# A change to a kernel

A Trainium2 kernel in Tile for eight cores. Each change is traced through the code before it is run; then its result is given, and at the end why.

## The inputs

From the reference program:

~~~python
D_MODEL = 1024
BATCH = 1
SEQ = 512
DEPTH = 2
GRID_W = 64
CTX_LEN = 256
EPS = 1e-6
GDN_HEADS = 8
GDN_DK = 64
GDN_DV = 64
GDN_KEY_W = GDN_HEADS * GDN_DK
GDN_VAL_W = GDN_HEADS * GDN_DV
CONV_W = 2 * GDN_KEY_W + GDN_VAL_W
CONV_K = 5
CHUNK = 64
MLA_HEADS = 8
QK_NOPE = 64
QK_ROPE = 32
V_DIM = 64
Q_LORA = 256
KV_LORA = 128
ROPE_THETA = 10000.0
AXIS_DIM = QK_ROPE // 2
Q_BLOCK = 128
MIX_WIDTH = GDN_VAL_W + MLA_HEADS * V_DIM
FFN_HIDDEN = -(-8 * D_MODEL // (3 * 256)) * 256
IN_SPLITS = (CONV_W, GDN_VAL_W, 2 * GDN_HEADS, 2 * GDN_HEADS, Q_LORA, KV_LORA, QK_ROPE)
IN_COLS = sum(IN_SPLITS)
kernel_name = 'hybrid_gdn_mla_dit_block'
_drawn_inputs = setup_float32
def setup_float32(seed: int = 0) -> dict:
    key = jax.random.key(0)
    ks = jax.random.split(key, 24)
    f32 = jnp.float32
    def nrm(k, shape, fan_in, scale=1.0):
        return jax.random.normal(k, shape, f32) * (scale * fan_in ** -0.5)
    def gain(k, shape):
        return 1.0 + 0.02 * jax.random.normal(k, shape, f32)
    dt = jnp.exp(jax.random.uniform(ks[9], (DEPTH, 2, GDN_HEADS), f32, math.log(1e-3), math.log(1e-1)))
    return {
        'x': jax.random.normal(ks[0], (BATCH, SEQ, D_MODEL), f32),
        'c': jax.random.normal(ks[1], (BATCH, D_MODEL), f32),
        'ctx': jax.random.normal(ks[2], (BATCH, CTX_LEN, D_MODEL), f32),
        'c_ctx': jax.random.normal(ks[3], (D_MODEL,), f32),
        'w_mod': nrm(ks[4], (DEPTH, D_MODEL, 6 * D_MODEL), D_MODEL, 0.5),
        'b_mod': 0.02 * jax.random.normal(ks[5], (DEPTH, 6 * D_MODEL), f32),
        'norm1_g': gain(ks[6], (DEPTH, D_MODEL)),
        'norm2_g': gain(ks[7], (DEPTH, D_MODEL)),
        'w_in': nrm(ks[8], (DEPTH, D_MODEL, IN_COLS), D_MODEL),
        'conv_w': nrm(ks[10], (DEPTH, CONV_K, CONV_W), CONV_K),
        'a_log': jnp.log(jax.random.uniform(ks[11], (DEPTH, 2, GDN_HEADS), f32, 1.0, 16.0)),
        'dt_bias': dt + jnp.log(-jnp.expm1(-dt)),
        'gdn_norm_g': gain(ks[12], (DEPTH, GDN_DV)),
        'q_norm_g': gain(ks[13], (DEPTH, Q_LORA)),
        'w_uq': nrm(ks[14], (DEPTH, Q_LORA, MLA_HEADS * (QK_NOPE + QK_ROPE)), Q_LORA),
        'kv_norm_g': gain(ks[15], (DEPTH, KV_LORA)),
        'w_ukv': nrm(ks[16], (DEPTH, KV_LORA, MLA_HEADS * (QK_NOPE + V_DIM)), KV_LORA),
        'w_out': nrm(ks[17], (DEPTH, MIX_WIDTH, D_MODEL), MIX_WIDTH),
        'w_gate': nrm(ks[18], (DEPTH, D_MODEL, FFN_HIDDEN), D_MODEL),
        'w_up': nrm(ks[19], (DEPTH, D_MODEL, FFN_HIDDEN), D_MODEL),
        'w_down': nrm(ks[20], (DEPTH, FFN_HIDDEN, D_MODEL), FFN_HIDDEN),
        'final_norm_g': gain(ks[21], (D_MODEL,)),
    }
def setup_float32(seed=0):
    import zlib
    import numpy as np
    out = dict(_drawn_inputs(seed))
    spreads = {}
    factors = {'norm1_g': 8.0,
     'norm2_g': 6.546,
     'gdn_norm_g': 8.0,
     'q_norm_g': 8.0,
     'kv_norm_g': 8.0,
     'final_norm_g': 2.742}
    for name, (base, spread) in spreads.items():
        noise = np.random.default_rng([zlib.crc32(name.encode()), seed]).standard_normal(out[name].shape)
        drawn = base * np.exp(spread * noise) if base else spread * noise
        out[name] = __import__('jax').numpy.asarray(drawn.astype(out[name].dtype))
    for name, factor in factors.items():
        out[name] = (out[name] * factor).astype(out[name].dtype)
    return out
def setup_inputs():
    return {k: jnp.asarray(v).astype(jnp.bfloat16) for k, v in setup_float32(0).items()}
~~~

## The kernel

This version passes the check below. Parts that the changes do not touch are left out, as marked.

~~~python
import math
import numpy as np
import concourse.bass as bass
import concourse.kernels.custom_comms.mesh as mesh
import concourse.tile as tile
from concourse import mybir
ACT = mybir.ActivationFunctionType
OP = mybir.AluOpType
AX = mybir.AxisListType
F32 = mybir.dt.float32
BF = mybir.dt.bfloat16
HF = mybir.dt.float16
RG = [list(range(8))]
EPS = 1e-6
NT = 768
C = 64
NCH = 12
# ... lines 18 to 28 left out
def _tables():
# ... lines 30 to 32 left out
    ident = np.eye(128)
# ... lines 34 to 53 left out
    cs = np.concatenate([np.cos(an).T, np.sin(an).T], axis=0)
# ... lines 55 to 59 left out
def kernel(tc: tile.TileContext, ins: dict, outs: list) -> None:
    nc = tc.nc
    V, S, G, T = nc.vector, nc.scalar, nc.gpsimd, nc.tensor
    out = outs[0]
    t_f32, t_bf, t_cs, t_own = _tables()
    def bc(ap, shape):
        return ap.to_broadcast(shape)
    SYNC = mybir.DependencyInfo(mybir.DependencyClass.Sync, mybir.DependencyReason.DATA)
    NOSYNC = mybir.DependencyInfo(mybir.DependencyClass.NoSync, mybir.DependencyReason.DATA)
    def after(inst, prev, info=SYNC):
        tc.add_manual_dep(inst.ins, prev.ins.name, info, reason="order")
# ... lines 71 to 78 left out
    def act(dst, src, fn, **kw):
        i = S.activation(dst, src, fn, **kw)
        if fn in (ACT.Exp, ACT.Ln, ACT.Silu):
            if table["load"] is not None:
                after(i, table["load"], NOSYNC)
            table["used"].append(i)
        return i
    SILU, EXPLN = "silu_and_others", "natural_log_exp_and_others"
    with tc.sbuf_pool(name="w", bufs=1) as wp, tc.sbuf_pool(name="a", bufs=1) as ap_, tc.psum_pool(name="ps", bufs=1) as pp:
        def sb(name, shape, dt=None, bufs=1, pool=None, tag=None):
            dt = dt or (BF if pool is not None else HF)
            return (pool or ap_).tile(shape, dt, name=name, tag=tag or name, bufs=bufs)
        def pg_(name):
            return pp.tile([128, 512], F32, name=name, tag="g", bufs=4)
        def pm2(name):
            return pp.tile([128, 1024], F32, name=name, tag="m2", bufs=1)
        def pm1(name):
            return pp.tile([128, 512], F32, name=name, tag="m1", bufs=2)
        pid_s = nc.sync.partition_id()
# ... lines 98 to 102 left out
        wmA, wmB = {}, {}
        def load_sec(l, sec, issue):
            if sec < 2:
                if sec == 0:
                    wmA[l] = sb(f"wmA{l}", [128, 2, 8, 128], pool=wp, tag="wmA")
                dst = wmA[l][:, sec]
            else:
# ... lines 110 to 116 stand in the diff
        load_sec(0, 1, plain)
        vb = sb("vb", [96, 128], pool=wp)
        V.memset(vb[:], 0.0)
        xin = sb("xin", [96, 1024], pool=wp)
# ... lines 121 to 148 stand in the diff
            d, wi = W[l], ins["w_in"][l]
            d["qk"] = sb(f"wqk{l}", [128, 8, 128], pool=wp)
            d["zv"] = sb(f"wzv{l}", [128, 8, 128], pool=wp)
            for nm, o0, base in (("qk", 0, 0), ("qk", 64, 512), ("zv", 64, 1024), ("zv", 0, 1536)):
                issue(d[nm][:, :, o0:o0 + 64], kp(wi[:, bass.ds(pid_s * 64 + base, 64)]))
        def load_shared(l, issue):
            d, wi = W[l], ins["w_in"][l]
            d["ab"] = sb(f"wab{l}", [128, 8, 32], pool=wp)
            issue(d["ab"][:], kp(wi[:, 2048:2080]))
            d["m"] = sb(f"wm{l}", [128, 8, 448], pool=wp)
            issue(d["m"][:, :, 0:416], kp(wi[:, 2080:2496]))
        def load_mla(l, issue):
            d = W[l]
            d["uq"] = sb(f"wuq{l}", [128, 2, 128], pool=wp)
            issue(d["uq"][:, :, 0:96], kp(ins["w_uq"][l]))
            d["ukv"] = sb(f"wukv{l}", [128, 128], pool=wp)
            issue(d["ukv"][:], ins["w_ukv"][l])
        def rot(l, nm, lo):
            src = W[l][nm][:, :, lo:lo + 32].rearrange("p k (a h e) -> p k a h e", a=2, h=2)
            dst = W[l][nm][:, :, lo + 32:lo + 64].rearrange("p k (a h e) -> p k a h e", a=2, h=2)
# ... lines 169 to 171 left out
        def rot_m(l):
            rot(l, "m", 384)
        def rot_u(l):
            rot(l, "uq", 64)
        def load_out(l, issue):
            d = W[l]
            d["o"] = sb(f"wo{l}", [128, 8, 1024], pool=wp, tag="wo")
            for hq in range(2):
                for hf in range(2):
                    issue(d["o"][64 * hf:64 * hf + 64, 4 * hq:4 * hq + 4],
                          ins["w_out"][l, 512 * hf + 256 * hq:512 * hf + 256 * hq + 256, :].rearrange("(h p) n -> p h n", p=64))
        def load_ffn(l, issue):
            d = W[l]
            for nm, src in (("g", "w_gate"), ("u", "w_up")):
                d[nm] = sb(f"w{nm}{l}", [128, 8, 352], pool=wp, tag=f"w{nm}")
                for hk in range(2):
                    issue(d[nm][:, 4 * hk:4 * hk + 4], kp(ins[src][l, 512 * hk:512 * hk + 512, :]))
            d["d"] = sb(f"wd{l}", [128, 3, 1024], pool=wp, tag="wd")
            issue(d["d"][:, 0:2, :], kp(ins["w_down"][l, 0:256, :]))
            issue(d["d"][0:96, 2, :], ins["w_down"][l, 256:352, :])
        onesr = sb("onesr", [128, 128], pool=wp)
# ... lines 193 to 206 left out
        ident, same_b, strict_b, i2_b = cb[:, 0:128], cb[:, 128:256], cb[:, 256:320], cb[:, 320:384]
        levm = [cb[:, 384 + 64 * q_:448 + 64 * q_] for q_ in range(6)]
# ... lines 209 to 216 left out
        vec = sb("vec", [128, 96], F32, pool=wp)
# ... lines 218 to 223 left out
        mods = [{}, {}]
        def mod_stage(l, wt, s0, ns):
            mps = pm1("mps")
            for j in range(ns):
# ... lines 228 to 234 stand in the diff
            for j in range(ns):
                sec = s0 + j
                mv = allm[:, :, 2 * j:2 * j + 2]
# ... lines 238 to 264 stand in the diff
            T.matmul(xv[:, k, 0:96], xin[:, 128 * k:128 * k + 128], ident[0:96, 0:96], start=True, stop=True)
        xT = sb("xT", [128, 8, 96], F32)
        V.tensor_copy(xT[:], xv[:, :, 0:96])
# ... lines 268 to 294 stand in the diff
                for (o0, n, t), v, sem in zip(pieces, views, cc.sems):
                    cc.remote_dma_broadcast_einops(v, h[:, :, o0:o0 + n], remote_sem=sem, repeat="R p k t -> S p k R t")
                for (o0, n, t), sem in zip(pieces, cc.sems):
                    cc.wait_inc(sem, 16, acquire=[t[:]])
# ... lines 299 to 302 left out
        v1 = sb("v1", [128, 6, 128])
        V.memset(v1[:, :, 0:64], 1.0)
        Sst = sb("Sst", [128, NCH, 64])
# ... lines 306 to 311 left out
        def conv_diag(l):
            a = sb(f"dqk{l}", [128, 5, 128], pool=wp)
            b = sb(f"dv{l}", [128, 5, 64], pool=wp)
            for t in range(5):
                V.tensor_scalar(a[:, t, :], ident, vec[:, 60 + 5 * l + t:61 + 5 * l + t], None, op0=OP.mult)
                V.tensor_scalar(b[64:128, t, :], i2_b[64:128, :], vec[64:128, 70 + 5 * l + t:71 + 5 * l + t], None, op0=OP.mult)
            dqk.append(a)
            dv.append(b)
# ... lines 320 to 342 stand in the diff
            ops = pm2("ops")
            ov = ops[:, 0:512].rearrange("p (j t) -> p j t", t=128)
            if l == 0:
                rot_m(0)
# ... lines 347 to 380 left out
            lall = sb("lall", [128, 4, NT])
            lvx = lall[:, :, 0:512].rearrange("p j (r t) -> p j r t", t=64)
            lvc = lall[:, :, 512:768].rearrange("p j (r t) -> p j r t", t=32)
            with tc.collective(replica_groups=RG, shared_outs=[gr[:], lall[:]], sems=2) as cc:
                s0, s1 = cc.sems
                cc.remote_dma_broadcast_einops(gr[:], gts[:], remote_sem=s0, rearrange="R p S j -> S p R j")
                cc.remote_dma_broadcast_einops(lvx, lat[:, :, 0:64], remote_sem=s1, repeat="R p j t -> S p j R t")
                cc.remote_dma_broadcast_einops(lvc, lat[:, :, 64:96], remote_sem=s1, repeat="R p j t -> S p j R t")
                cc.wait_inc(s0, 16, acquire=[gr[:]])
                cc.wait_inc(s1, 32, acquire=[lall[:]])
            kT = lall[:, 3, :]
            ckv = lall[:, 2, :]
# ... lines 393 to 397 left out
            for o0, n, p0, hal in seg:
# ... lines 399 to 410 left out
                act(qks[:, o0:o0 + n], qkc[:, 0:n], ACT.Silu)
                vc = pg_("vc")
                for t in range(5):
                    T.matmul(vc[64:128, 0:n], dv[l][64:128, t, :], prev[64:128, p0 - 2 + t:p0 - 2 + t + n], start=t == 0, stop=t == 4)
# ... lines 415 to 430 stand in the diff
                sl = slice(o0, o0 + n)
                qsq = sb("qsq", [128, 512], BF, bufs=2)
                V.tensor_tensor(qsq[:, 0:n], qks[:, sl], qks[:, sl], op=OP.mult)
                qss = pg_("qss")
# ... lines 435 to 440 left out
            GB = sb("GB", [128, 2, NCH], F32)
            gv = gr[:].rearrange("p r (k d) -> p k r d", d=2)
            for d in range(2):
                V.tensor_copy(GB[64 * d:64 * d + 64, :, 0:8], gv[0:64, :, :, d])
# ... lines 445 to 450 stand in the diff
            gc_ = sb("gc_", [128, 5, NCH], F32)
            V.tensor_copy(gc_[:, 0, :], sp[:, 0:12])
            V.tensor_copy(gc_[:, 1, :], sp[:, 16:28])
            V.tensor_tensor(gc_[:, 3, :], gc_[:, 1, :], gc_[:, 0, :], op=OP.subtract)
# ... lines 455 to 457 left out
            def col(ap2, g):
                a, b = GRP[g]
                return bc(ap2[:, a:b].unsqueeze(2), B6)
            def msk(m):
                return bc(m.unsqueeze(1), B6)
            def v6(t):
                return t[:, 0:384].rearrange("p (c i) -> p c i", i=64)
            def fl(t):
# ... lines 466 to 486 stand in the diff
                kb = QK[64:128, 0, cl].rearrange("p (c i) -> p c i", i=64)
                qb = QK[64:128, 1, cl].rearrange("p (c i) -> p c i", i=64)
                vb_ = vs[64:128, cl].rearrange("p (c i) -> p c i", i=64)
                gb = pg_("gb")
                T.matmul(gb[:, 0:384], same_f, fl(gm[g]), start=True, stop=True)
                ers[g] = sb(f"er{g}", [128, 384])
                act(ers[g][:], gb[:, 0:384], ACT.Exp)
                X = sb(f"X{g}", B6, F32, tag=f"gm{g}")
                V.tensor_tensor(X[:], v6(gb), gmp[g][:], op=OP.subtract)
# ... lines 496 to 502 stand in the diff
                V.tensor_tensor(Nm[g][:], v6(gp), EN[g][:], op=OP.mult)
                R_[g] = g6("Rm", g, bufs=2)
# ... lines 505 to 514 stand in the diff
                kb = QK[64:128, 0, cl].rearrange("p (c i) -> p c i", i=64)
                qb = QK[64:128, 1, cl].rearrange("p (c i) -> p c i", i=64)
                vb_ = vs[64:128, cl].rearrange("p (c i) -> p c i", i=64)
                ktp = pg_("ktp")
# ... lines 519 to 526 left out
                S.copy(vt[g][:], v6(vtp))
                kqp = pg_("kqp")
                halves(lambda c, s: T.matmul(v6(kqp)[s, c, :], kb[:, c, :], qb[:, c, :], start=True, stop=True))
                PT[g] = g6("PT", g)
# ... lines 531 to 556 stand in the diff
                U[g] = g6("U", g)
                V.tensor_tensor(U[g][:], v6(up), col(GB[:, 1, :], g), op=OP.mult)
                wpp = pg_("wpp")
                halves(lambda c, s: T.matmul(v6(wpp)[s, c, :], R_[g][s, c, :], ke[g][s, c, :], start=True, stop=True))
                Wt[g] = g6("Wt", g)
                V.tensor_tensor(Wt[g][:], v6(wpp), col(GB[:, 1, :], g), op=OP.mult)
                mp = pg_("mp")
# ... lines 564 to 572 stand in the diff
                    c, cn = order[n][d], order[n + 1][d]
                    s = slice(64 * d, 64 * d + 64)
                    st = pg_("st")
# ... lines 576 to 591 stand in the diff
                for c in range(n // 64):
                    oo = op_[0:64, 64 * c:64 * c + 64]
                    T.matmul(oo, ck(U, al, c0 + c), ck(PT, al, c0 + c), start=True, stop=False)
                    T.matmul(oo, Sst[:, c0 + c, :], ck(Qt, al, c0 + c), start=False, stop=True)
                osq = sb("osq", [64, 512], BF)
                S.activation(osq[:, 0:n], op_[0:64, 0:n], ACT.Square)
                oss = pg_("oss")
                T.matmul(oss[0:64, 0:n], ones64[:], osq[:, 0:n], start=True, stop=True)
                ors = sb("ors", [64, 512], F32)
                rsqrt(ors[:, 0:n], oss[0:64, 0:n], 64)
# ... lines 602 to 690 stand in the diff
            if not last:
                hallx2 = sb("hallx", [128, 8, 512])
# ... lines 693 to 695 left out
                hallx2 = sb("hallx", [128, 8, 256])
# ... lines 697 to 699 left out
            for (o0, n), (_, _, hal) in zip(place, pieces):
                for ht in range(3):
                    m = 128 if ht < 2 else 96
                    pg = pg_("pg")
                    pu = pg if n == 256 else pg_("pu")
                    u0 = 256 if n == 256 else 0
                    for k in range(8):
                        T.matmul(pg[0:m, 0:n], w["g"][:, k, 128 * ht:128 * ht + m], hal[:, k, :], start=k == 0, stop=k == 7)
# ... lines 708 to 722 stand in the diff
                    for q_, (o0, n) in enumerate(place):
                        pd = pg_("pd")
                        for ht in range(3):
                            m = 128 if ht < 2 else 96
                            T.matmul(pd[:, 0:n], w["d"][0:m, ht, 128 * dt:128 * dt + 128], hh[0:m, ht, o0:o0 + n], start=ht == 0, stop=ht == 2)
                        dst = tok(fo, j, o0, n)
                        src = pd[:, 0:n].rearrange("p (s t) -> p s t", s=8)
                        gcol = md["g2"][:, dt, (1 if o0 == 512 else 0):(2 if o0 == 512 else 1)]
# ... lines 731 to 734 left out
                mesh.tile_mesh_einops_device(tc, fr[:, :, :, 0:nt], fo[:, :, :, 0:nt], rearrange="R p S k t -> S p R k t", replica_groups=RG)
                sm = pm1("sm")
                smv = sm[:, 0:192].rearrange("p (k t) -> p k t", t=96)[:, :, 0:nt]
# ... lines 738 to 754 stand in the diff
~~~

## The check

Each version is built for the chip and then run in the instruction-level simulator with its race detector on. The run must end, and the outputs must be finite and agree with the reference within bounds. A version can fail by a data race, a semaphore race, a deadlock, NaN or inf, wrong values, a read of memory that it has not written, or a refusal by the build. The simulator fills memory that was never written with NaN and refuses most reads of bytes that still belong to an earlier tile. Tile gives a tile its slot at its first write; tiles of one tag take their slots in the order in which the code first writes them, while other ready work may be reordered; a deadlock over slots is found when the kernel is built. The race detector takes semaphore waits and drains, with what follows from them, as order. Queue order serves between TensorE's matmuls and transposes, except in the row-tile case below; on another engine it does not order a compute instruction's write after an earlier compute instruction's read, whatever the distance. It also counts as data races, when nothing orders them, two engines on one PSUM bank and 32-partition quadrant, reads included; two matmuls from different row tiles of one tiling mode into one bank and quadrant; and two Pool instructions in which different Q7 cores both read or both write the same 16 partitions, the cores being counted from each operand's start partition. A wait on an engine's compute instruction covers its earlier compute instructions. Most reads of SBUF or PSUM bytes last written under another tensor's name are refused, padding included.

## Change 1, to the kernel above

~~~diff
--- before.py
+++ after.py
@@ -110,7 +110,7 @@
                 if sec == 2:
                     wmB[l] = sb(f"wmB{l}", [128, 4, 8, 128], pool=wp, tag="wmB")
                 dst = wmB[l][:, sec - 2]
-            issue(dst, ins["w_mod"][l][:, bass.ds(pid_s * 128 + 1024 * sec, 128)].rearrange("(k p) c -> p k c", p=128))
+            return issue(dst, ins["w_mod"][l][:, bass.ds(pid_s * 128 + 1024 * sec, 128)].rearrange("(k p) c -> p k c", p=128))
         def plain(dst, src):
             return nc.sync.dma_start(out=dst, in_=src)
         load_sec(0, 0, plain)
@@ -121,28 +121,32 @@
         q = nc.scalar
         q.dma_start(out=xin[0:64, :], in_=ins["x"][0, :, :])
         q.dma_start(out=xin[64:96, :], in_=ins["ctx"][0, :, :])
+        nc.sync.dma_start(out=vb[40:52, :], in_=ins["b_mod"].rearrange("l (s q) -> (l s) q", q=1024)[:, bass.ds(pid_s * 128, 128)])
+        cw = ins["conv_w"].rearrange("l t c -> (l t) c")
+        nc.sync.dma_start(out=vb[60:70, 0:64], in_=cw[:, bass.ds(pid_s * 64, 64)])
+        nc.sync.dma_start(out=vb[60:70, 64:128], in_=cw[:, bass.ds(pid_s * 64 + 512, 64)])
+        nc.sync.dma_start(out=vb[70:80, 64:128], in_=cw[:, bass.ds(pid_s * 64 + 1024, 64)])
+        q = nc.gpsimd
         q.dma_start(out=vb[0:16, :], in_=ins["norm1_g"].rearrange("l (k p) -> (l k) p", p=128))
-        nc.sync.dma_start(out=vb[40:52, :], in_=ins["b_mod"].rearrange("l (s q) -> (l s) q", q=1024)[:, bass.ds(pid_s * 128, 128)])
         q.dma_start(out=vb[16:32, :], in_=ins["norm2_g"].rearrange("l (k p) -> (l k) p", p=128))
         q.dma_start(out=vb[32:40, :], in_=ins["final_norm_g"].rearrange("(k p) -> k p", p=128))
         q.dma_start(out=vb[52:56, :], in_=ins["q_norm_g"].rearrange("l (k p) -> (l k) p", p=128))
         q.dma_start(out=vb[56:58, :], in_=ins["kv_norm_g"][:, :])
         q.dma_start(out=vb[58:60, 0:64], in_=ins["gdn_norm_g"][:, :])
-        cw = ins["conv_w"].rearrange("l t c -> (l t) c")
-        nc.sync.dma_start(out=vb[60:70, 0:64], in_=cw[:, bass.ds(pid_s * 64, 64)])
-        nc.sync.dma_start(out=vb[60:70, 64:128], in_=cw[:, bass.ds(pid_s * 64 + 512, 64)])
-        nc.sync.dma_start(out=vb[70:80, 64:128], in_=cw[:, bass.ds(pid_s * 64 + 1024, 64)])
         vrow = sb("vrow", [1, 64], pool=wp)
         q.dma_start(out=vrow[:, 0:32], in_=ins["a_log"].rearrange("l d h -> (l d h)").unsqueeze(0))
         q.dma_start(out=vrow[:, 32:64], in_=ins["dt_bias"].rearrange("l d h -> (l d h)").unsqueeze(0))
         W = [{}, {}]
-        pend = []
-        def bulk(dst, src):
-            i = nc.sync.dma_start(out=dst, in_=src)
-            if len(pend) >= 2:
-                after(i, pend[-2])
-            pend.append(i)
-            return i
+        def gated(first):
+            seen = [first]
+            def issue(dst, src):
+                i = nc.sync.dma_start(out=dst, in_=src)
+                after(i, seen[0] if len(seen) < 3 else seen[-2])
+                if len(seen) in (2,):
+                    after(i, seen[0])
+                seen.append(i)
+                return i
+            return issue
         def kp(a):
             return a.rearrange("(k p) c -> p k c", p=128)
         def load_head(l, issue):
@@ -228,7 +232,7 @@
                 for k in range(8):
                     T.matmul(mps[:, 2 * j:2 * j + 2], wt[:, j, k, :], scT[:, :, k], start=k == 0, stop=k == 7)
             mine = sb(f"mmine{l}{s0}", [128, 2 * ns], F32)
-            trig = V.tensor_tensor(mine[:].rearrange("p (j c) -> p j c", c=2), mps[:, 0:2 * ns].rearrange("p (j c) -> p j c", c=2),
+            V.tensor_tensor(mine[:].rearrange("p (j c) -> p j c", c=2), mps[:, 0:2 * ns].rearrange("p (j c) -> p j c", c=2),
                                    bc(vec[:, 40 + 6 * l + s0:40 + 6 * l + s0 + ns].unsqueeze(2), [128, ns, 2]), op=OP.add)
             allm = sb(f"mall{l}{s0}", [128, 8, 2 * ns], F32)
             mesh.tile_mesh_allgather_device(tc, allm[:], mine[:], "R p f -> S p R f", replica_groups=RG)
@@ -238,27 +242,24 @@
                 if sec in (1, 4):
                     nm, gcol = ("A1", 8 * l) if sec == 1 else ("A2", 16 + 8 * l)
                     A = sb(f"{nm}{l}", [128, 8, 2], F32)
-                    V.scalar_tensor_tensor(A[:], in0=mv, scalar=1.0, in1=bc(vec[:, gcol:gcol + 8].unsqueeze(2), [128, 8, 2]), op0=OP.add, op1=OP.mult)
+                    i = V.scalar_tensor_tensor(A[:], in0=mv, scalar=1.0, in1=bc(vec[:, gcol:gcol + 8].unsqueeze(2), [128, 8, 2]), op0=OP.add, op1=OP.mult)
                     mods[l][nm] = A
+                    ret = i
+                elif sec in (0, 3):
+                    B = sb(f"B{sec}{l}", [128, 8, 2])
+                    ret = V.tensor_copy(B[:], mv)
+                    mods[l]["sh1" if sec == 0 else "sh2"] = B
                 else:
-                    mods[l][{0: "sh1", 2: "g1", 3: "sh2", 5: "g2"}[sec]] = mv
-            return trig
-        trig = mod_stage(0, wmA[0], 0, 2)
-        def gated(first):
-            st = {"n": 0}
-            def issue(dst, src):
-                i = nc.sync.dma_start(out=dst, in_=src)
-                if st["n"] == 0:
-                    after(i, first)
-                st["n"] += 1
-                pend.append(i)
-                return i
-            return issue
-        load_head(0, gated(trig))
+                    mods[l]["g1" if sec == 2 else "g2"] = mv
+            return ret
+        load_shared(0, plain)
+        g0 = gated(mod_stage(0, wmA[0], 0, 2))
+        load_head(0, g0)
         cf = sb("cf", list(t_f32.shape), F32, pool=wp)
         same_f, ublk_f, u2_f, maskpos_f, i2_f = cf[:, 0:128], cf[:, 128:256], cf[:, 256:320], cf[:, 320:384], cf[:, 384:448]
         cs = sb("cs", [128, 512], F32, pool=wp)
         cso = sb("cso", [128, 96], F32, pool=wp)
+        g0(cso[64:128, :], nc.inline_tensor(t_own, name="tab_own")[:, bass.ds(pid_s * 96, 96)])
         xps = pm2("xps")
         xv = xps[:].rearrange("p (k t) -> p k t", t=128)
         for k in range(8):
@@ -268,27 +269,33 @@
         def rsqrt(dst, src, n, bias=0.0):
             act(dst, src, ACT.Ln, bias=epsb[0:n, :])
             act(dst, dst, ACT.Exp, scale=-0.5, bias=bias)
-        def norm_mod(A, B, nt, dst):
-            sq = sb("sq", [128, 8, 96], BF)
-            S.activation(sq[:, :, 0:nt], xT[:, :, 0:nt], ACT.Square)
-            ss = pm1("ss")
-            for k in range(8):
-                T.matmul(ss[:, 0:nt], onesr[:], sq[:, k, 0:nt], start=k == 0, stop=k == 7)
-            rs = sb("rs", [128, 96], F32)
-            rsqrt(rs[:, 0:nt], ss[:, 0:nt], 128)
-            hx = sb("hx", [128, 8, 96], F32)
-            parts = ([(64, 32, 1)] if nt == 96 else []) + [(0, 64, 0)]
-            for o0, n, c in parts:
-                sc = bc(A[:, :, c:c + 1], [128, 8, n]) if A is not None else bc(vec[:, 32:40].unsqueeze(2), [128, 8, n])
-                V.tensor_tensor(hx[:, :, o0:o0 + n], xT[:, :, o0:o0 + n], sc, op=OP.mult)
-            for o0, n, c in parts:
-                r_ = bc(rs[:, o0:o0 + n].unsqueeze(1), [128, 8, n])
-                if B is None:
-                    i = V.tensor_tensor(dst[:, :, o0:o0 + n], hx[:, :, o0:o0 + n], r_, op=OP.mult)
-                else:
-                    V.tensor_tensor(hx[:, :, o0:o0 + n], hx[:, :, o0:o0 + n], r_, op=OP.mult)
-                    i = V.tensor_tensor(dst[:, :, o0:o0 + n], hx[:, :, o0:o0 + n], bc(B[:, :, c:c + 1], [128, 8, n]), op=OP.add)
-            return i
+        def halves_of(nt):
+            return [(64, 32, 1), (0, 64, 0)] if nt == 96 else [(0, 32, 0), (32, 32, 0)]
+        class Norm:
+            def __init__(self, nt, A=None, B=None):
+                self.nt, self.A, self.B = nt, A, B
+                self.sq = sb("sq", [128, 8, 96], BF)
+                self.ss = pm2("ss")
+                self.hx = sb("hx", [128, 8, 96], F32)
+            def feed(self, lo, hi):
+                nt, ks = self.nt, slice(lo, hi)
+                S.activation(self.sq[:, ks, 0:nt], xT[:, ks, 0:nt], ACT.Square)
+                for k in range(lo, hi):
+                    T.matmul(self.ss[:, 0:nt], onesr[:], self.sq[:, k, 0:nt], start=k == 0, stop=k == 7)
+                for o0, n, c in ([(64, 32, 1)] if nt == 96 else []) + [(0, 64, 0)]:
+                    sc = self.A[:, ks, c:c + 1] if self.A is not None else vec[:, 32 + lo:32 + hi].unsqueeze(2)
+                    V.tensor_tensor(self.hx[:, ks, o0:o0 + n], xT[:, ks, o0:o0 + n], bc(sc, [128, hi - lo, n]), op=OP.mult)
+            def finish(self, dst):
+                nt = self.nt
+                rs = sb("rs", [128, 96], F32)
+                rsqrt(rs[:, 0:nt], self.ss[:, 0:nt], 128)
+                for o0, n, c in halves_of(nt):
+                    r_ = bc(rs[:, o0:o0 + n].unsqueeze(1), [128, 8, n])
+                    d = dst[:, :, o0:o0 + n]
+                    i = V.tensor_tensor(d, self.hx[:, :, o0:o0 + n], r_, op=OP.mult)
+                    if self.B is not None:
+                        i = V.tensor_tensor(d, d, bc(self.B[:, :, c:c + 1], [128, 8, n]), op=OP.add)
+                return i
         def gather_tokens(h, pieces):
             views = [t[:].rearrange("p k (r t) -> p k r t", t=n) for _, n, t in pieces]
             with tc.collective(replica_groups=RG, shared_outs=[t[:] for _, _, t in pieces], sems=len(pieces)) as cc:
@@ -320,23 +327,24 @@
         GRP = ((6, 12), (0, 6))
         B6 = [128, 6, 64]
         scale = 96.0 ** -0.5
-        def layer(l):
+        def layer(l, norm1):
             last = l == 1
             w = W[l]
             md = mods[l]
             nq = 512 if last else NT
             nt = 64 if last else 96
             h = sb("h", [128, 8, 96])
-            hi = norm_mod(md["A1"], md["sh1"], 96, h[:])
+            hi = norm1.finish(h[:])
             hallc = sb("hallc", [128, 8, 256])
             hallx = sb("hallx", [128, 8, 512])
             gather_tokens(h, [(64, 32, hallc), (0, 64, hallx)])
             if l == 0:
-                g0 = gated(hi)
-                load_shared(0, g0)
-                g0(cso[64:128, :], nc.inline_tensor(t_own, name="tab_own")[:, bass.ds(pid_s * 96, 96)])
-                g0(cf[:], nc.inline_tensor(t_f32, name="tab_f32")[:])
+                g1 = gated(hi)
+                g1(cf[:], nc.inline_tensor(t_f32, name="tab_f32")[:])
+                load_mla(0, g1)
+                g1(cs[64:128, :], nc.inline_tensor(t_cs, name="tab_cs")[:])
                 conv_diag(0)
+                conv_diag(1)
             ogt = pm1("ogt")
             for k in range(8):
                 T.matmul(ogt[0:96, 0:32], h[:, k, :], w["ab"][:, k, :], start=k == 0, stop=k == 7)
@@ -415,16 +423,83 @@
                 act(vs[64:128, o0:o0 + n], vc[64:128, 0:n], ACT.Silu)
             use_table(EXPLN)
             if l == 0:
-                g1 = gated(i)
-                load_mla(0, g1)
                 rot_u(0)
-                g1(cs[64:128, :], nc.inline_tensor(t_cs, name="tab_cs")[:])
+                g2 = gated(i)
                 for sec in range(2, 6):
-                    load_sec(0, sec, bulk)
-                load_out(0, bulk)
-                load_ffn(0, bulk)
-                load_sec(1, 0, bulk)
-                load_sec(1, 1, bulk)
+                    load_sec(0, sec, g2)
+                load_out(0, g2)
+                load_sec(1, 0, g2)
+                load_sec(1, 1, g2)
+                load_ffn(0, g2)
+                load_shared(1, g2)
+                load_head(1, g2)
+                load_mla(1, g2)
+            else:
+                load_ffn(1, gated(i))
+            yS = sb("yS", [128, 8, 96])
+            def mla():
+                for o0, n in ((0, 512), (512, 256)):
+                    knp = pm1("knp")
+                    T.matmul(knp[0:64, 0:n], w["ukv"][:, 0:64], ckv[:, o0:o0 + n], start=True, stop=True)
+                    S.copy(kT[0:64, o0:o0 + n], knp[0:64, 0:n])
+                yield
+                vp = pm1("vp")
+                for kt in range(6):
+                    T.matmul(vp[:, 64 * kt:64 * kt + 64], ckv[:, 128 * kt:128 * kt + 128], w["ukv"][:, 64:128], start=True, stop=True)
+                S.copy(v1[:, :, 64:128], vp[:, 0:384].rearrange("p (k c) -> p k c", c=64))
+                yield
+                qT = sb("qT", [128, NT])
+                for o0, n in ((0, 512), (512, 256)):
+                    if o0 >= nq:
+                        continue
+                    qp_ = pm1("qp_")
+                    for k in range(2):
+                        T.matmul(qp_[:, 0:n], w["uq"][:, k, :], lall[:, k, o0:o0 + n], start=k == 0, stop=k == 1)
+                    if o0 == 0:
+                        qrt = sb("qrt", [128, 512], F32, tag="rd")
+                        V.tensor_tensor(qrt[64:128, :], qp_[64:128, 0:512], cs[64:128, :], op=OP.mult)
+                        V.tensor_tensor(qT[64:96, 0:512], qrt[64:96, :], qrt[96:128, :], op=OP.add)
+                        S.mul(qT[0:64, o0:o0 + n], qp_[0:64, 0:n], scale)
+                    else:
+                        S.mul(qT[0:96, o0:o0 + n], qp_[0:96, 0:n], scale)
+                    yield
+                mxb = sb("mxb", [128, 6], BF)
+                blocks = [(0, 512, range(6))] + ([] if last else [(512, 256, range(4, 6))])
+                for lo, nqq, kts in blocks:
+                    for qt in range(lo // 128, (lo + nqq) // 128):
+                        sp_ = pm2("sp_")
+                        qsl = qT[0:96, 128 * qt:128 * qt + 128]
+                        if lo == 0:
+                            T.matmul(sp_[:, 0:512], qsl, kT[0:96, 0:512], start=True, stop=True)
+                        T.matmul(sp_[:, 512:768], qsl, kT[0:96, 512:768], start=True, stop=True)
+                        V.reduce_max(mxb[:, qt:qt + 1], sp_[:, lo:768], axis=AX.X)
+                        yield
+                    rowp = pm1("rowp")
+                    for qt in range(lo // 128, (lo + nqq) // 128):
+                        T.matmul(rowp[0:1, 128 * qt - lo:128 * qt - lo + 128], mxb[:, qt:qt + 1], ident, start=True, stop=True)
+                    S.mul(qT[96:97, lo:lo + nqq], rowp[0:1, 0:nqq], -1.0)
+                for lo, nqq, kts in blocks:
+                    ov_ = pm1("ov_")
+                    for i_, kt in enumerate(kts):
+                        sT = pm1("sT") if i_ % 2 else pm2("sT")
+                        T.matmul(sT[:, 0:nqq], kT[0:97, 128 * kt:128 * kt + 128], qT[0:97, lo:lo + nqq], start=True, stop=True)
+                        pT = sb("pT", [128, 512], bufs=3)
+                        act(pT[:, 0:nqq], sT[:, 0:nqq], ACT.Exp)
+                        T.matmul(ov_[:, 0:nqq], v1[:, kt, :], pT[:, 0:nqq], start=i_ == 0, stop=i_ == len(kts) - 1)
+                        yield
+                    rd = sb("rd", [128, 512], F32)
+                    act(rd[64:128, 0:nqq], ov_[0:64, 0:nqq], ACT.Ln)
+                    act(rd[64:128, 0:nqq], rd[64:128, 0:nqq], ACT.Exp, scale=-1.0)
+                    tl = nqq // 8
+                    o0 = 0 if lo == 0 else 64
+                    V.tensor_tensor(yS[64:128, :, o0:o0 + tl], ov_[64:128, 0:nqq].rearrange("p (s t) -> p s t", t=tl),
+                                    rd[64:128, 0:nqq].rearrange("p (s t) -> p s t", t=tl), op=OP.mult)
+                    yield
+            steps = mla()
+            def adv(n=1):
+                for _ in range(n):
+                    next(steps, None)
+            adv(2)
             V.tensor_scalar(zg[:], zg[:], vec[0:64, 58 + l:59 + l], None, op0=OP.mult)
             QK = sb("QK", [128, 2, NT])
             for o0, n, p0, hal in seg:
@@ -445,6 +520,7 @@
                 for e in range(2):
                     V.tensor_copy(GB[64 * d + 32 * e:64 * d + 32 * e + 32, :, 8:12],
                                   gv[64:96].rearrange("p k (c e) d -> p k c e d", e=2)[:, :, :, e, d])
+            adv(2 if not last else 1)
             sp = pm1("sp")
             T.matmul(sp[:, 0:12], ublk_f, GB[:, 0, :], start=True, stop=True)
             T.matmul(sp[:, 16:28], same_f, GB[:, 0, :], start=True, stop=True)
@@ -466,21 +542,21 @@
                 return t[:].rearrange("p c i -> p (c i)")
             def g6(name, g, dt=None, bufs=1):
                 return sb(f"{name}{g}", B6, dt, bufs=bufs)
-            gm, gmp, mN, glI = {}, {}, {}, {}
+            gm, gmp, glI = {}, {}, {}
+            bh = sb("bh", [128, NCH])
+            V.tensor_copy(bh[:], GB[:, 1, :])
             for g in range(2):
                 gm[g] = g6("gm", g, F32)
                 G.tensor_tensor(gm[g][:], col(GB[:, 0, :], g), msk(u2_f), op=OP.mult)
                 gmp[g] = g6("gmp", g, F32)
                 G.tensor_tensor(gmp[g][:], col(gc_[:, 0, :], g), msk(maskpos_f), op=OP.add)
-                mN[g] = g6("mN", g)
-                G.tensor_tensor(mN[g][:], col(GB[:, 1, :], g), msk(strict_b), op=OP.mult)
             def halves(fn):
                 for c in range(6):
                     for d in range(2):
                         fn(c, slice(64 * d, 64 * d + 64))
             id64 = ident[64:128, 64:128]
             EP, EN, qg, ke, kg, vt, Nm, PT = {}, {}, {}, {}, {}, {}, {}, {}
-            U, Wt, MT, Qt, R_, T_, ers = {}, {}, {}, {}, {}, {}, {}
+            U, Wt, MT, Qt, R_, T_, ers, Nl = {}, {}, {}, {}, {}, {}, {}, {}
             for g in range(2):
                 a, b = GRP[g]
                 cl = slice(64 * a, 64 * b)
@@ -496,7 +572,7 @@
                 EP[g] = g6("EP", g)
                 act(EP[g][:], X[:], ACT.Exp)
                 EN[g] = sb(f"EN{g}", B6, tag=f"Wt{g}")
-                V.tensor_tensor(EN[g][:], EP[g][:], mN[g][:], op=OP.mult)
+                V.tensor_tensor(EN[g][:], EP[g][:], col(bh, g), op=OP.mult)
                 gp = pg_("gp")
                 halves(lambda c, s: T.matmul(v6(gp)[s, c, :], kb[:, c, :], kb[:, c, :], start=True, stop=True))
                 Nm[g] = g6("Nm", g)
@@ -505,10 +581,14 @@
                 T_[g] = g6("Tm", g, bufs=2)
                 V.tensor_tensor(R_[g][:], Nm[g][:], msk(levm[0]), op=OP.mult)
                 V.tensor_tensor(R_[g][:], R_[g][:], msk(i2_b), op=OP.add)
-                zp = pg_("zp")
-                halves(lambda c, s: T.matmul(v6(zp)[s, c, :], Nm[g][s, c, :], ident[s, s], start=True, stop=True))
-                V.tensor_tensor(T_[g][:], v6(zp), msk(levm[0]), op=OP.mult)
-                V.tensor_tensor(T_[g][:], T_[g][:], msk(i2_b), op=OP.add)
+                tp = pg_("tp")
+                halves(lambda c, s: T.matmul(v6(tp)[s, c, :], R_[g][s, c, :], ident[s, s], start=True, stop=True))
+                S.copy(T_[g][:], v6(tp))
+                adv()
+                Nl[g] = {}
+                for lv in range(1, 6):
+                    Nl[g][lv] = g6("Nl", g, bufs=3)
+                    (V if lv < 3 else G).tensor_tensor(Nl[g][lv][:], Nm[g][:], msk(levm[lv]), op=OP.mult)
             for g in range(2):
                 a, b = GRP[g]
                 cl = slice(64 * a, 64 * b)
@@ -531,26 +611,27 @@
                 V.tensor_tensor(PT[g][:], v6(kqp), EP[g][:], op=OP.mult)
                 qg[g] = g6("qg", g)
                 V.tensor_tensor(fl(qg[g]), QK[:, 1, cl], ers[g][:], op=OP.mult)
+                adv()
                 glI[g] = g6("glI", g)
                 G.tensor_tensor(glI[g][:], col(gc_[:, 4, :], g), msk(i2_f), op=OP.mult)
             for lv in range(1, 6):
                 for g in range(2):
                     zp = pg_("zp")
-                    halves(lambda c, s: T.matmul(v6(zp)[s, c, :], Nm[g][s, c, :], T_[g][s, c, :], start=True, stop=True))
+                    halves(lambda c, s: T.matmul(v6(zp)[s, c, :], Nl[g][lv][s, c, :], T_[g][s, c, :], start=True, stop=True))
                     Z = g6("Z", g, bufs=2)
-                    V.tensor_tensor(Z[:], v6(zp), msk(levm[lv]), op=OP.mult)
-                    rp = pg_("rp")
-                    T.matmul(rp[:, 0:384], ident, fl(R_[g]), start=True, stop=False, skip_group_check=True)
-                    halves(lambda c, s: T.matmul(v6(rp)[s, c, :], Z[s, c, :], R_[g][s, c, :], start=False, stop=c == 5, skip_group_check=True))
-                    R2 = g6("Rm", g, bufs=2)
-                    S.copy(R2[:], v6(rp))
+                    V.tensor_tensor(Z[:], v6(zp), msk(i2_b), op=OP.add)
                     if lv < 5:
                         tp = pg_("tp")
                         halves(lambda c, s: T.matmul(v6(tp)[s, c, :], R_[g][s, c, :], Z[s, c, :], start=True, stop=True))
                         T2 = g6("Tm", g, bufs=2)
-                        V.tensor_tensor(T2[:], v6(tp), T_[g][:], op=OP.add)
+                        S.copy(T2[:], v6(tp))
                         T_[g] = T2
+                    rp = pg_("rp")
+                    halves(lambda c, s: T.matmul(v6(rp)[s, c, :], Z[s, c, :], R_[g][s, c, :], start=True, stop=True))
+                    R2 = g6("Rm", g, bufs=2)
+                    S.copy(R2[:], v6(rp))
                     R_[g] = R2
+                    adv()
             for g in range(2):
                 up = pg_("up")
                 halves(lambda c, s: T.matmul(v6(up)[s, c, :], R_[g][s, c, :], vt[g][s, c, :], start=True, stop=True))
@@ -564,9 +645,19 @@
                 halves(lambda c, s: T.matmul(v6(mp)[s, c, :], Wt[g][s, c, :], kg[g][s, c, :], start=True, stop=True))
                 MT[g] = g6("MT", g)
                 V.tensor_tensor(MT[g][:], glI[g][:], v6(mp), op=OP.subtract)
+                qp = pg_("qp")
+                halves(lambda c, s: T.matmul(v6(qp)[s, c, :], Wt[g][s, c, :], PT[g][s, c, :], start=True, stop=True))
+                Qt[g] = g6("Qt", g)
+                V.tensor_tensor(Qt[g][:], qg[g][:], v6(qp), op=OP.subtract)
+                adv()
             def ck(d, s, c):
                 g = 0 if c >= 6 else 1
                 return d[g][s, c - GRP[g][0], :]
+            mod_stage(l, wmB[l], 2, 4)
+            if l == 0:
+                mod_stage(1, wmA[1], 0, 2)
+                for sec in range(2, 6):
+                    wl = load_sec(1, sec, g2)
             order = [(8 + n, 11 - n) for n in range(4)] + [(n, 7 - n) for n in range(8)]
             for n in range(11):
                 for d in range(2):
@@ -576,16 +667,8 @@
                     T.matmul(st[s, 0:64], ck(kg, s, c), ck(U, s, c), start=True, stop=n == 0)
                     if n:
                         T.matmul(st[s, 0:64], ck(MT, s, c), Sst[s, c, :], start=False, stop=True)
-                    if d == 0:
-                        V.tensor_copy(Sst[s, cn, :], st[s, 0:64])
-                    else:
-                        S.copy(Sst[s, cn, :], st[s, 0:64])
-            for g in range(2):
-                qp = pg_("qp")
-                halves(lambda c, s: T.matmul(v6(qp)[s, c, :], Wt[g][s, c, :], PT[g][s, c, :], start=True, stop=True))
-                Qt[g] = g6("Qt", g)
-                V.tensor_tensor(Qt[g][:], qg[g][:], v6(qp), op=OP.subtract)
-            yS = sb("yS", [128, 8, 96])
+                    V.tensor_copy(Sst[s, cn, :], st[s, 0:64])
+                adv()
             al = slice(0, 128)
             for o0, n, c0, tl, y0 in (((512, 256, 8, 32, 64),) if not last else ()) + ((0, 512, 0, 64, 0),):
                 op_ = pg_("op_")
@@ -602,89 +685,29 @@
                 V.tensor_tensor(ors[:, 0:n], op_[0:64, 0:n], ors[:, 0:n], op=OP.mult)
                 V.tensor_tensor(yS[0:64, :, y0:y0 + tl], ors[:, 0:n].rearrange("p (s t) -> p s t", t=tl),
                                 zg[:, o0:o0 + n].rearrange("p (s t) -> p s t", t=tl), op=OP.mult)
-            for o0, n in ((0, 512), (512, 256)):
-                knp = pm1("knp")
-                T.matmul(knp[0:64, 0:n], w["ukv"][:, 0:64], ckv[:, o0:o0 + n], start=True, stop=True)
-                S.copy(kT[0:64, o0:o0 + n], knp[0:64, 0:n])
-            vp = pm1("vp")
-            for kt in range(6):
-                T.matmul(vp[:, 64 * kt:64 * kt + 64], ckv[:, 128 * kt:128 * kt + 128], w["ukv"][:, 64:128], start=True, stop=True)
-            V.tensor_copy(v1[:, :, 64:128], vp[:, 0:384].rearrange("p (k c) -> p k c", c=64))
-            qT = sb("qT", [128, NT])
-            for o0, n in ((0, 512), (512, 256)):
-                if o0 >= nq:
-                    continue
-                qp_ = pm1("qp_")
-                for k in range(2):
-                    T.matmul(qp_[:, 0:n], w["uq"][:, k, :], lall[:, k, o0:o0 + n], start=k == 0, stop=k == 1)
-                S.mul(qT[0:64, o0:o0 + n], qp_[0:64, 0:n], scale)
-                if o0 == 0:
-                    qrt = sb("qrt", [128, 512], F32, tag="rd")
-                    V.tensor_tensor(qrt[64:128, :], qp_[64:128, 0:512], cs[64:128, :], op=OP.mult)
-                    V.tensor_tensor(qT[64:96, 0:512], qrt[64:96, :], qrt[96:128, :], op=OP.add)
-                else:
-                    V.tensor_scalar(qT[64:96, 512:768], qp_[64:96, 0:256], scale, None, op0=OP.mult)
-            mx = sb("mx", [128, 6], F32)
-            mxb = sb("mxb", [128, 6], BF)
-            for lo, nqq, kts in ((0, 512, range(6)), (512, 256, range(4, 6))):
-                if lo >= nq:
-                    continue
-                for qt in range(lo // 128, (lo + nqq) // 128):
-                    sp_ = pm2("sp_")
-                    qsl = qT[0:96, 128 * qt:128 * qt + 128]
-                    if lo == 0:
-                        T.matmul(sp_[:, 0:512], qsl, kT[0:96, 0:512], start=True, stop=True)
-                    T.matmul(sp_[:, 512:768], qsl, kT[0:96, 512:768], start=True, stop=True)
-                    V.reduce_max(mx[:, qt:qt + 1], sp_[:, lo:768], axis=AX.X)
-                    V.tensor_scalar(mxb[:, qt:qt + 1], mx[:, qt:qt + 1], -1.0, None, op0=OP.mult)
-                rowp = pm1("rowp")
-                for qt in range(lo // 128, (lo + nqq) // 128):
-                    T.matmul(rowp[0:1, 128 * qt - lo:128 * qt - lo + 128], mxb[:, qt:qt + 1], ident, start=True, stop=True)
-                S.copy(qT[96:97, lo:lo + nqq], rowp[0:1, 0:nqq])
-                ov_ = pm1("ov_")
-                for i_, kt in enumerate(kts):
-                    sT = pm2("sT")
-                    T.matmul(sT[:, 0:nqq], kT[0:97, 128 * kt:128 * kt + 128], qT[0:97, lo:lo + nqq], start=True, stop=True)
-                    pT = sb("pT", [128, 512], bufs=3)
-                    act(pT[:, 0:nqq], sT[:, 0:nqq], ACT.Exp)
-                    T.matmul(ov_[:, 0:nqq], v1[:, kt, :], pT[:, 0:nqq], start=i_ == 0, stop=i_ == len(kts) - 1)
-                rd = sb("rd", [128, 512], F32)
-                act(rd[64:128, 0:nqq], ov_[0:64, 0:nqq], ACT.Ln)
-                act(rd[64:128, 0:nqq], rd[64:128, 0:nqq], ACT.Exp, scale=-1.0)
-                tl = nqq // 8
-                o0 = 0 if lo == 0 else 64
-                V.tensor_tensor(yS[64:128, :, o0:o0 + tl], ov_[64:128, 0:nqq].rearrange("p (s t) -> p s t", t=tl),
-                                rd[64:128, 0:nqq].rearrange("p (s t) -> p s t", t=tl), op=OP.mult)
+            adv(40)
             if l == 0:
-                mod_stage(0, wmB[0], 2, 4)
-                mod_stage(1, wmA[1], 0, 2)
-                for sec in range(2, 6):
-                    load_sec(1, sec, bulk)
-                mod_stage(1, wmB[1], 2, 4)
-                load_shared(1, bulk)
-                load_head(1, bulk)
-                load_mla(1, bulk)
                 rot_m(1)
                 rot_u(1)
-                conv_diag(1)
-                load_out(1, bulk)
-                load_ffn(1, bulk)
             yr = sb("yr", [128, 8, 96])
             mesh.tile_mesh_einops_device(tc, yr[:, :, 0:nt], yS[:, :, 0:nt], rearrange="R p S t -> S p R t", replica_groups=RG)
-            yp = pm2("yp")
-            yv = yp[:].rearrange("p (k t) -> p k t", t=128)
-            for dt in range(8):
-                for hd in range(8):
-                    T.matmul(yv[:, dt, 0:nt], w["o"][:, hd, 128 * dt:128 * dt + 128], yr[:, hd, 0:nt], start=hd == 0, stop=hd == 7)
-            yg = sb("hx", [128, 8, 96], F32)
-            parts = [(0, 64, 0)] + ([] if last else [(64, 32, 1)])
+            yv = []
+            for hk in range(2):
+                yp = pg_("yp")
+                yv.append(yp[:, 0:384].rearrange("p (k t) -> p k t", t=96))
+                for dt in range(4):
+                    for hd in range(8):
+                        T.matmul(yv[hk][:, dt, 0:nt], w["o"][:, hd, 512 * hk + 128 * dt:512 * hk + 128 * dt + 128], yr[:, hd, 0:nt], start=hd == 0, stop=hd == 7)
+            norm2 = Norm(nt, md["A2"], md["sh2"])
             for hk in range(2):
                 ks = slice(4 * hk, 4 * hk + 4)
-                for o0, n, c in parts:
-                    V.tensor_tensor(yg[:, ks, o0:o0 + n], yv[:, ks, o0:o0 + n], bc(md["g1"][:, ks, c:c + 1], [128, 4, n]), op=OP.mult)
-                V.tensor_tensor(xT[:, ks, 0:nt], xT[:, ks, 0:nt], yg[:, ks, 0:nt], op=OP.add)
+                yg = sb("yg", [128, 4, 96], F32)
+                for o0, n, c in [(0, 64, 0)] + ([] if last else [(64, 32, 1)]):
+                    V.tensor_tensor(yg[:, :, o0:o0 + n], yv[hk][:, :, o0:o0 + n], bc(md["g1"][:, ks, c:c + 1], [128, 4, n]), op=OP.mult)
+                V.tensor_tensor(xT[:, ks, 0:nt], xT[:, ks, 0:nt], yg[:, :, 0:nt], op=OP.add)
+                norm2.feed(4 * hk, 4 * hk + 4)
             h2 = sb("h", [128, 8, 96])
-            norm_mod(md["A2"], md["sh2"], nt, h2[:, :, 0:nt])
+            norm2.finish(h2)
             use_table(SILU)
             hallc2 = sb("hallc", [128, 8, 256])
             hh = sb("hh", [128, 3, NT])
@@ -708,15 +731,18 @@
                     for k in range(8):
                         T.matmul(pu[0:m, u0:u0 + n], w["u"][:, k, 128 * ht:128 * ht + m], hal[:, k, :], start=k == 0, stop=k == 7)
                     sg = sb("sg", [128, 512], bufs=2)
-                    act(sg[0:m, 0:n], pg[0:m, 0:n], ACT.Silu)
+                    i = act(sg[0:m, 0:n], pg[0:m, 0:n], ACT.Silu)
+                    if not last and (o0, ht) == (0, 0):
+                        load_out(1, gated(i))
                     V.tensor_tensor(hh[0:m, ht, o0:o0 + n], sg[0:m, 0:n], pu[0:m, u0:u0 + n], op=OP.mult)
             use_table(EXPLN)
             def tok(t, j, o0, n):
                 if not last:
                     return t[:, :, j, 64:96] if o0 else t[:, :, j, 0:64]
                 return t[:, :, j, 32:64] if o0 else t[:, :, j, 0:32]
+            nxt = Norm(64) if last else Norm(96, mods[1]["A1"], mods[1]["sh1"])
             for pc in range(4):
-                fo = sb("fo", [128, 8, 2, 96], bufs=2)
+                fo = sb("fo", [128, 8, 2, 96], tag="QK" if pc % 2 else "fo")
                 fr = sb("fr", [128, 8, 2, 96], bufs=2)
                 for j in range(2):
                     dt = 2 * pc + j
@@ -738,17 +764,26 @@
                 for r in range(8):
                     T.matmul(smv, ident, fr[:, r, :, 0:nt], start=r == 0, stop=r == 7)
                 V.tensor_tensor(xT[:, 2 * pc:2 * pc + 2, 0:nt], xT[:, 2 * pc:2 * pc + 2, 0:nt], smv, op=OP.add)
-        layer(0)
-        layer(1)
+                nxt.feed(2 * pc, 2 * pc + 2)
+            return nxt
+        norm1 = Norm(96, mods[0]["A1"], mods[0]["sh1"])
+        norm1.feed(0, 8)
+        fin = layer(1, layer(0, norm1))
         hf = sb("hf", [128, 8, 96], BF)
-        norm_mod(None, None, 64, hf[:, :, 0:64])
-        fp = pm1("fp")
-        for k in range(8):
+        fin.finish(hf)
+        fp = [pg_("fp"), pg_("fp")]
+        fs = sb("fs", [128, 512], BF)
+        fall = sb("fall", [128, 2, 8, 256], BF, tag="hallx")
+        for k in (0, 1, 4, 5, 2, 3, 6, 7):
             hs = slice(64 * (k // 4), 64 * (k // 4) + 64)
-            T.matmul(fp[hs, 128 * (k % 4):128 * (k % 4) + 128], hf[:, k, 0:64], ident, start=True, stop=True)
-        fs = sb("fs", [128, 512], BF)
-        V.tensor_copy(fs[:], fp[:])
-        fall = sb("fall", [128, 8, 512], BF, tag="hallx")
-        mesh.tile_mesh_allgather_device(tc, fall[:], fs[:], "R p f -> S p R f", replica_groups=RG)
-        for hv in range(2):
-            nc.sync.dma_start(out=out[0, :, 512 * hv:512 * hv + 512].rearrange("(r t) c -> t r c", t=64), in_=fall[64 * hv:64 * hv + 64])
+            T.matmul(fp[k % 4 // 2][hs, 128 * (k % 2):128 * (k % 2) + 128], hf[:, k, 0:64], ident, start=True, stop=True)
+        with tc.collective(replica_groups=RG, shared_outs=[fall[:]], sems=2) as cc:
+            for e in range(2):
+                (S.copy if e else V.tensor_copy)(fs[:, 256 * e:256 * e + 256], fp[e][:, 0:256])
+                cc.remote_dma_broadcast_einops(fall[:, e], fs[:, 256 * e:256 * e + 256], remote_sem=cc.sems[e], repeat="R p f -> S p R f")
+            for e in range(2):
+                cc.wait_inc(cc.sems[e], 16, acquire=[fall[:, e]])
+        for e in range(2):
+            for hv in range(2):
+                c0 = 512 * hv + 256 * e
+                (nc.sync if hv else nc.scalar).dma_start(out=out[0, :, c0:c0 + 256].rearrange("(r t) c -> t r c", t=64), in_=fall[64 * hv:64 * hv + 64, e])
~~~

### Trace

1. Hunks in order.
 - `load_sec` returns its DMA.
 - The `vb` and `vrow` loads move between queues, and `bulk`/`pend` becomes a `gated` chain.
 - `mod_stage` returns a V instruction, and the shifts get tiles `B{sec}{l}`.
 - `load_shared(0)` and `cso` load earlier.
 - `norm_mod` becomes class `Norm` (`sq`, `hx`, `ss` in tag m2), split into feed and finish.
 - `layer` takes `norm1`, and `conv_diag(1)` and the cs/MLA loads move up.
 - MLA becomes a generator stepped by `adv`, with `sT` in m1 or m2.
 - `mN` gives way to `bh`; `Nl` (bufs=3) and a new doubling recurrence appear.
 - `Qt` and `mod_stage` move before or near the scan, and the scan copies all go to V.
 - `yp` becomes two g tiles and `yg` gets its own tag.
 - `fo` alternates between tags fo and QK.
 - The final gather is split into two pieces.

2. Loads. `vb` gets V's memset, then DMAs from sync and gpsimd into rows 0:80. Each write follows the memset by Tile's tracking, and both sides are BF, so nothing casts. `vrow` is likewise plain.

3. `gated(first)`: the first DMA has len(seen)=1 and waits on `first`. The second has len 2 and waits on seen[0], recorded twice to the same effect. The third waits on seen[1], the fourth on seen[2]. Every edge points backwards, so the chain cannot cycle. For g2, `load_sec(1, 2..5)` needs the slot of wmB0, whose reader `mod_stage(0, wmB[0], 2, 4)` is written before it and needs only earlier g2 loads. `load_out(1)` (tag wo) follows the layer-0 yp matmuls, and `load_ffn(1)` sits in layer 1, after the layer-0 FFN readers. No ring appears.

4. `mod_stage` return: sections (0,1) end with ret set at sec 1; sections 2..5 set it at 3 and 4. `mods[1]["A1"]` is needed by `nxt = Norm(96, mods[1]["A1"], ...)` in layer 0's FFN, and `mod_stage(1, wmA[1], 0, 2)` runs in layer 0 before it. A2, g1 and g2 of layer 1 come from `mod_stage(l, wmB[l], 2, 4)` there. Each is filled before use.

5. `Norm`: m2 has one slot. norm1's `ss` is first written after xv is copied to xT and is read by `finish` before `ops = pm2("ops")`. norm2's `ss` follows `adv(40)`, so the sp_/sT tiles are done. nxt's `ss` is written over pc=0..3 with start at k=0 and stop at k=7; the tiles in between are pd (g) and sm (m1), so no other m2 tile asks for the slot. PSUM: the first_mm clear covers only the bank and quadrants written, as the Trainium skill's PSUM page states, and nothing else writes that bank. `hx` of nxt begins after `norm2.finish` has read the old one, and `sq` after the matmuls of `norm2.feed` have. For nt=64, `halves_of` covers 0:32 and 32:64; feed covers 0:64.

6. Does `finish` keep the value? hx = xT·A, times rs into dst, then plus B in place: the old formula with one fp16 rounding between. For the final norm, A is None and vec 32+lo:32+hi is used, the final_norm_g columns. It agrees.

7. Generator counts. Layer 0 yields: knp 1, vp 1, q 2, sp_ 4+2, block 0 6+1, block 1 2+1; total 20. Calls before `mod_stage`: 2+2+2+2+10+2=20. Layer 1: 1+1+1+4+7=14 against 19 calls. So no MLA tile is left live when `mps` asks for m1.

8. m1 has two slots: could `ov_` starve sT? kt0 uses m2 and then ov_ is written into slot A; kt1's sT takes B, released by the Exp; kt3 and kt5 take B again. Slots come from a free pool, so ov_ in A does not block. In block 1, ov_ takes B after kt5, and its kt=1 sT takes A after the yS multiply has read the first ov_. `sp` in the main flow comes before any ov_. It drains.

9. MLA data. knp and vp read ckv after the lall wait; `rot_u(0)` and the cs load precede the q step. `qrt` shares tag rd and is read into qT before rd is written. The negated maximum now comes from `S.mul(..., -1.0)` instead of the -1.0 on V, the same row. `V.reduce_max(mxb...)` writes bf16 straight from PSUM into SBUF; a maximum accumulates nothing, so rounding happens once as before. Rows 96:97 of kT are prepared in left-out lines that this change does not touch.

10. `Nl`: five tiles per g in three slots, written before their readers. For g=0, lv1 and lv2 go on V, lv3 on G; lv4 waits for the zp matmuls of lv1, lv5 for those of lv2. Does anything those need sit behind lv4 on G? zp at lv1 needs Nl[0][1] (V) and T_[0] (S copy). Nl[1][1..2] are on V too. Nl[1][3] on G stands after Nl[0][5], which needs lv2's zp for g=0, and that needs lv1's Z, S copies and Nl[0][2]. None needs Nl[1][3] or `glI`, which is first read at MT. Even in strict G order the line moves.

11. Algebra. T starts as R transposed. Z = I + Nlᵀ T; tp = Rᵀ Z = T + T Nlᵀ T; rp = Zᵀ R = R + R Nl R. Masking N before multiplying equals masking the product when T is block-diagonal and the mask takes whole blocks. At lv=5, T is skipped and R is final. rp and tp both read the old R_[g], with Rm and Tm at bufs 2. Right.

12. Is the strict mask still needed? `EN = EP * col(bh)` drops `strict_b`, so Nm now keeps its diagonal, and any sign held in strict_b would be lost. N enters R only through `msk(levm[0])` and Nl through `msk(levm[lv])`. If levm is zero on the diagonal and carries the sign, nothing changes; the left-out table lines decide that. The old code put the same levm on Nm and on its transpose, which fits off-diagonal block masks, and EP is also the weight of PT, so the far triangle is already removed by maskpos. No printed line shows a fault.

13. Scan and rest. V writes both halves of Sst; each st is its own g tile. `Qt` needs Wt, PT and qg, all written earlier. The two yp tiles hold g slots until the g1 products. `fo` under tag QK has 8·2·96=1536 elements, as QK has 2·768; QK's readers end before the FFN. SBUF growth: Nl 4608 B and yg 1536 B, less mN 1536 and one fo 3072; about 1.5 KiB net, and the total cannot be formed.

14. Output. fp[0] takes k=0,1 in rows 0:64 and 4,5 in rows 64:128; fp[1] takes 2,3 and 6,7. Column 512·hv+256·e matches. Each semaphore receives one broadcast and `wait_inc(..., 16)` matches `gather_tokens`. fs halves are written before each broadcast, and V and S read different banks.

15. Weighing. The riskiest new access is Nl's fourth and fifth tile in three slots, closed by `halves(... Nl[g][lv] ... T_[g] ...)` needing nothing behind it on G. Residual doubt is the dropped strict mask, which would give wrong values, then the bf16 reduce_max. The forecast is a pass.

Verdict before the run: it passes the check (chance of passing: 73 in 100).

### Result

The version passed the check.

## Why change 1 passed

A near version read memory that it had not written, or went out of bounds:

~~~text
concourse.bass_interp.WorkerFailure: Worker process crashed during simulation: 1 (exit code 1), 2 (exit code 1), 3 (exit code 1), 4 (exit code 1), 5 (exit code 1), 6 (exit code 1), 7 (exit code 1), 8 (exit code 1)
Worker 1 raised RuntimeError: Attempt to read data for sbuf tensor wm1_474 (id: 68) accessed memory that's partially uninitialized
(The other workers' errors are in this exception's `raised`, and on stderr.)
~~~

From that version to this one:

~~~diff
--- before.py
+++ after.py
@@ -687,4 +687,7 @@
                                 zg[:, o0:o0 + n].rearrange("p (s t) -> p s t", t=tl), op=OP.mult)
             adv(40)
+            if l == 0:
+                rot_m(1)
+                rot_u(1)
             yr = sb("yr", [128, 8, 96])
             mesh.tile_mesh_einops_device(tc, yr[:, :, 0:nt], yS[:, :, 0:nt], rearrange="R p S t -> S p R t", replica_groups=RG)
~~~

The break that the near version shows is in layer 1's rotated weight columns. `load_shared` makes `wm1` as `[128, 8, 448]`, but its DMA fills only `d["m"][:, :, 0:416]`. `load_mla` likewise fills 0:96 of the 128 columns of `wuq1`. The last 32 columns of each come only from `rot`, which reads `lo:lo + 32` and writes `lo + 32:lo + 64`: 416:448 for `rot_m`, 96:128 for `rot_u`.

The change moves `load_shared(1)`, `load_head(1)` and `load_mla(1)` up to the `g2` chain and deletes most of the old `if l == 0:` block. `rot_m(1)` and `rot_u(1)` stay after `adv(40)`, later in the code than `load_shared(1, g2)` and `load_mla(1, g2)`. Tile therefore tracks them behind those loads, and layer 1 reads whole tiles.

The near version lacks exactly those two calls. All eight workers crashed, and the message names `wm1_474` as "partially uninitialized", which fits columns 416:448 never being written. The line that reads `w["m"]` is left out; a matmul there is the likely reader. `wuq1` would likely fail too, since `w["uq"][:, k, :]` is printed (not run). The rule comes from the check and the message: most reads of never-written bytes are refused.

On a chip. No chip run of this version is shown, and a pass in the simulator leaves that open.

The trace in hindsight. The forecast was right. The pass rests mainly on steps 7, 8, 10 and 11: generator counts, `m1` slots, `Nl` slots and algebra, whose numbers recount apart from one label. Step 8 is false in "its kt=1 sT takes A": block 1 has `range(4, 6)`, so the `m1` tile there belongs to `i_` = 1, kt = 5; the slot conclusion stands. Step 6 counts "one fp16 rounding", but the new shift tiles `B{sec}{l}` are fp16 too, copied from the F32 gather, so the shift is also rounded; the pass shows that the values stay within bounds.

The trace never asked who fills the last 32 columns of `wm1` and `wuq1`; step 9 names only `rot_u(0)`. Step 12 rested on left-out tables, and the pass settles that dropping `strict_b` keeps values within bounds. It also settles the bf16 `reduce_max` doubt.

To carry over. When a change moves weight loads and trims the block that followed them, compare each tile's shape with the columns its DMAs fill, and check that the call writing the remainder still stands after the load and before the first full-width read.
